# A change to a kernel

A Trainium2 kernel in raw Bass. Each change is traced through the code before it is run; then its result is given, and at the end why.

## The inputs

From the reference program:

~~~python
D_MODEL = 1024
BATCH = 1
SEQ = 128
DEPTH = 2
DEC_BATCH = 1
DEC_SEQ = 256
PAST_LEN = 128
GRID_W = 64
HEAD_DIM = 64
N_HEADS_NA = 8
WIN_ROWS = 8
WIN_COLS = 16
N_HEADS_SWA = 4
N_KV_SWA = 2
SWA_RADIUS = 128
SWA_BLOCK = 128
N_HEADS_RET = 4
RET_CHUNK = 128
CTX_Q_BLOCK = 128
WIDTH_NA = N_HEADS_NA * HEAD_DIM
WIDTH_SWA = N_HEADS_SWA * HEAD_DIM
WIDTH_KV_SWA = N_KV_SWA * HEAD_DIM
WIDTH_RET = N_HEADS_RET * HEAD_DIM
IN_SPLITS = (WIDTH_NA, WIDTH_NA, WIDTH_NA, WIDTH_SWA, WIDTH_KV_SWA, WIDTH_KV_SWA,
             WIDTH_RET, WIDTH_RET, WIDTH_RET, WIDTH_RET, D_MODEL, D_MODEL, D_MODEL)
IN_COLS = sum(IN_SPLITS)
N_GROUPS = 4
EXPERTS_PER_GROUP = 4
N_EXPERTS = N_GROUPS * EXPERTS_PER_GROUP
TOP_K_EXPERT = 2
D_EXPERT = D_MODEL // 4
ROPE_BASE = 10000.0
EPS = 1e-6
kernel_name = "hybrid_dit_natten_swa_retention_hmoe_step"
F32 = jnp.float32
~~~

The reference program's inputs, by name, type and shape:

~~~text
x_prompt: float32 [1, 128, 1024]
x_sample: float32 [1, 256, 1024]
c: float32 [1, 1024]
cache_na_k: float32 [1, 2, 8, 128, 64]
cache_na_v: float32 [1, 2, 8, 128, 64]
cache_swa_k: float32 [1, 2, 2, 128, 64]
cache_swa_v: float32 [1, 2, 2, 128, 64]
state_ret: float32 [1, 2, 2, 4, 64, 64]
c_ctx: float32 [1024]
ada_w: float32 [2, 1024, 6144]
ada_b: float32 [2, 6144]
norm1_g: float32 [2, 1024]
norm2_g: float32 [2, 1024]
w_in: float32 [2, 1024, 6144]
na_rpb: float32 [2, 8, 15, 31]
swa_sink: float32 [2, 4]
ret_decay: float32 [2, 2, 4]
ret_norm_g: float32 [2, 256]
w_br_na: float32 [2, 512, 1024]
w_br_swa: float32 [2, 256, 1024]
w_br_ret: float32 [2, 256, 1024]
w_out: float32 [2, 1024, 1024]
router_group_w: float32 [2, 1024, 4]
router_group_b: float32 [2, 4]
router_expert_w: float32 [2, 1024, 16]
router_expert_b: float32 [2, 16]
w_gate: float32 [2, 16, 1024, 256]
w_up: float32 [2, 16, 1024, 256]
w_down: float32 [2, 16, 256, 1024]
final_norm_g: float32 [1024]
~~~

## The kernel

This version passes the check below. Parts that the changes do not touch are left out, as marked.

~~~python
from contextlib import ExitStack
import numpy as np
import concourse.bass as bass
from concourse import mybir
F32 = mybir.dt.float32
F32R = mybir.dt.float32r
U32 = mybir.dt.uint32
I32 = mybir.dt.int32
ALU = mybir.AluOpType
ACT = mybir.ActivationFunctionType
AX_X = mybir.AxisListType.X
P = 128
D = 1024
DEPTH = 2
TILES = 3
TOK = TILES * P
KT = D // P
GRID_W = 64
HD = 64
# ... lines 20 to 24 left out
N_EXP, N_GRP, D_EXP = 16, 4, 256
# ... lines 26 to 28 left out
CAP = 96
EXTRA = 7
ALL_BLOCKS = N_EXP + EXTRA
# ... lines 32 to 36 left out
Z_CHUNKS = Z_COLS // CH
# ... lines 38 to 65 left out
    for item in ORDER:
        if item[0] in ("gate", "up", "down"):
# ... lines 68 to 96 left out
C_TOKEN = 1383
C_BLOCKS = 1389
C_END = 1412
# ... lines 100 to 140 left out
def build(nc, a, out):
    ctx = ExitStack()
    with ctx:
        def sb(name, shape, dtype=F32):
            return ctx.enter_context(nc.sbuf_tensor(name, shape, dtype))
        def sem(name):
            return ctx.enter_context(nc.semaphore(name))
# ... lines 148 to 152 left out
        arena = sb("arena", [P, 60 * 256])
# ... lines 154 to 171 left out
        yb = arena[0:CAP, 4096:8192].rearrange("p (b c) -> p b c", b=4)
        hgT = arena[:, 8192:8192+16*CAP].rearrange("p (b k n) -> p b k n", b=2, k=KT)
        act_t = arena[:, 9728:9728+4*CAP].rearrange("p (b c) -> p b c", b=2)
        aT = arena[:, 10112:10112+4*CAP].rearrange("p (b c) -> p b c", b=2)
        hotsum = arena[:, 4096:4144].rearrange("p (t e) -> p t e", e=16)
        e16 = arena[:, 4144:4208].rearrange("p (n e) -> p n e", e=16)
        owner = arena[:, 4208:4208 + 16 * EXTRA].rearrange("p (n e) -> p n e", e=16)
        ownerf = arena[:, 4320:4320 + EXTRA]
        r16 = arena[:, 4328:4520].rearrange("p (n t e) -> p n t e", n=4, t=TILES)
        lo = arena[:, 4520:4580].rearrange("p (t c) -> p t c", t=TILES)
        rmod = arena[:, 4608:4656].rearrange("p (t e) -> p t e", e=16)
        hot_rmod = arena[:, 4656:4752].rearrange("p (k t e) -> p k t e", k=2, e=16)
# ... lines 184 to 191 stand in the diff
        def slot_tile(slot):
            if slot < SLOTS:
                return ring[:, slot]
            n = slot - SLOTS
            at = arena[:, 10496 + 2048 * n:10496 + 2048 * (n + 1)] if n < 2 else biasT[:, 2048 * (n - 2):2048 * (n - 1)]
            return at.rearrange("p (k c) -> p k c", k=KT)
        biasT = sb("biasT", [P, HEADS_NA * BIAS_W + P])
        oT = biasT[:, 0:KT * TOK].rearrange("p (b n) -> p b n", n=TOK)
# ... lines 200 to 205 stand in the diff
        xn = work[:, 0:3072].rearrange("p (t c) -> p t c", t=TILES)
        rot = work[:, 1536:1536 + TILES * 384].rearrange("p (t c) -> p t c", t=TILES)
        rprod = work[:, 0:1536].rearrange("p (n t h i) -> p n t h i", n=4, t=2, h=6)
# ... lines 209 to 214 left out
        zT = work[:, 768:768 + KT * TOK].rearrange("p (b n) -> p b n", n=TOK)
        br_u = work[:, 0:384]
        br_w = work[:, 384:768]
        cst = sb("cst", [P, C_END])
# ... lines 219 to 232 left out
        scale = sb("scale", [P, 2, KT, 2])
# ... lines 234 to 240 left out
        zero1 = sb("zero1", [P, 1])
# ... lines 242 to 261 left out
        r1 = sb("r1", [P, 8, TILES])
# ... lines 263 to 267 left out
        ps = ctx.enter_context(nc.psum_tensor("ps", [P, 8, 512], F32))
# ... lines 269 to 280 left out
        ada_row = sem("ada_row")
# ... lines 282 to 288 left out
        gb_psum, GB = sem("gb_psum"), 8
        gb_ready = sem("gb_ready")
        x_ready, XR = sem("x_ready"), 6
# ... lines 292 to 305 left out
        quarter_done = sem("quarter_done")
        QD = 3 * (Z_CHUNKS + G_CHUNKS + 4)
        zt_dve, ZD = sem("zt_dve"), Z_CHUNKS // 4
        zt_act = sem("zt_act")
# ... lines 310 to 364 left out
        places_ready = sem("places_ready")
# ... lines 366 to 379 left out
        def down_source(l, e, q):
            wd = slot_tile(SLOT["down", l, e]).rearrange("p k c -> p (k c)").rearrange("p (j n) -> p j n", n=D)
            return wd[:, q % 2, q // 2 * 512:(q // 2 + 1) * 512]
# ... lines 383 to 396 stand in the diff
        stored = sem("stored")
        w_in = a["w_in"]
        w_br = [a["w_br_na"], a["w_br_swa"], a["w_br_ret"]]
        GROUPS = [(t, kind) for kind in range(3) for t in range(TILES)]
        SCALED = (0, 1, 2, 3, 8, 9, 13, 14)
        POSITION = [0, 2, 1, 3]
        def blocks(l, e):
            return l * N_EXP + e
        ADA_ROW = {}
        for item in ORDER:
# ... lines 407 to 417 left out
        def hi_quarter(eng, l, seg, c, q):
# ... lines 419 to 427 left out
            else:
                eng.wait_ge(quarter_done, l * QD + (3 * n + max(q - 1, 0) + 1))
            if seg == "g":
                j, k0 = q // 2, 4 * (q % 2)
                eng.activation(gate_weights(w_hi, q), ring[:, slot, k0:k0 + 4, j * P:(j + 1) * P], ACT.Copy).then_inc(whi_ready, 1)
            else:
                eng.activation(w_hi[:, q % 2], ring[:, slot, 2 * q:2 * q + 2, :], ACT.Copy).then_inc(whi_ready, 1)
        def lo_quarter(eng, l, seg, c, q):
            n = SPLIT[seg] + c
            eng.wait_ge(whi_ready, l * QUARTERS + (4 * n + q + 1))
            if seg == "g":
                j, k0 = q // 2, 4 * (q % 2)
                eng.tensor_tensor(gate_weights(w_lo, q), ring[:, SLOT[seg, l, c], k0:k0 + 4, j * P:(j + 1) * P],
                                  gate_weights(w_hi, q).bitcast(F32), ALU.subtract).then_inc(wlo_ready, 1)
            else:
                eng.tensor_tensor(w_lo[:, q % 2], ring[:, SLOT[seg, l, c], 2 * q:2 * q + 2, :], w_hi[:, q % 2].bitcast(F32),
                                  ALU.subtract).then_inc(wlo_ready, 1)
        BY_PARITY = (2, 3)
# ... lines 446 to 452 stand in the diff
            sp.dma_start(lgt[:, 0, :], a["ret_decay"].rearrange("l r h -> (l r h)").unsqueeze(0).to_broadcast([P, 16])).then_inc(init_loaded, 16)
            sp.dma_start(cst[:, :], a["consts"][:, 0:C_END]).then_inc(cst_loaded, 16)
            def source(item):
                kind, l = item[0], item[1]
                if kind == "ada":
                    first = item[2] * D + item[3] * CH
# ... lines 459 to 466 left out
                if kind == "down":
                    return a["w_down"][l, item[2]].rearrange("(j p) c -> p j c", j=2)
                return a["w_gate" if kind == "gate" else "w_up"][l, item[2]].rearrange("(p k) c -> p k c", k=KT)
            def put(item):
# ... lines 471 to 476 stand in the diff
                if item[0] == "br":
                    _, l, s = item
                    for w, k0, kn in ((0, 0, 4), (1, 4, 2), (2, 6, 2)):
                        sp.dma_start(ring[:, slot, k0:k0 + kn, :],
                                     w_br[w][l].rearrange("(k p) c -> p k c", p=P)[:, :, s * CH:(s + 1) * CH]
                                     ).then_inc(slot_loaded[slot], 16)
                elif item[0] == "down":
                    sp.dma_start(slot_tile(slot).rearrange("p k c -> p (k c)").rearrange("p (j n) -> p j n", n=D),
                                 source(item)).then_inc(slot_loaded[slot], 16)
                elif item[0] in ("z", "out"):
                    sp.dma_start(ring[:, slot].rearrange("p k c -> p (k c)").rearrange("p (k n) -> p k n", n=512),
                                 source(item)).then_inc(slot_loaded[slot], 16)
                else:
                    sp.dma_start(slot_tile(slot), source(item)).then_inc(slot_loaded[slot], 16)
            for item in ORDER:
                put(item)
                if item == ("ada", 0, 0, 3):
                    sp.dma_start(once, a["consts"][:, C_END:C_ALL]).then_inc(once_loaded, 16)
                if item[0] == "down" and item[2] == N_EXP - 1:
                    l = item[1]
                    sp.wait_ge(routed, l + 1)
                    extra = sp.value_load(extra_i[0:1, 0:1], min_val=0, max_val=EXTRA)
                    with sp.If(extra > 0):
                        sp.wait_ge(chunk_done, SEQ["down", l, N_EXP - 1] + 1)
                        for n in range(EXTRA):
                            owner_of = sp.value_load(extra_i[0:1, n + 1:n + 2], min_val=0, max_val=N_EXP - 1)
                            e = sp.snap(owner_of + l * N_EXP)
                            if n:
                                sp.wait_ge(ov_y, l * EXTRA + n)
                            for slot, name in enumerate(("w_gate", "w_up", "w_down")):
# ... lines 507 to 510 left out
                                else:
                                    sp.dma_start(ring[:, slot], w.rearrange("a (p k) c -> p (a k) c", k=KT)).then_inc(ov_w, 16)
                        sp.wait_ge(ov_y, l * EXTRA + EXTRA)
                    with sp.Else():
                        sp.sem_inc(ov_w, 16 * 3 * EXTRA)
        @block.tensor
        def _(pe):
            def loaded(item):
                pe.wait_ge(slot_loaded[SLOT[item]], LOADED[item])
            def ada_chunk(l, sec, c):
                item = ("ada", l, sec, c)
                bank = ada_bank(l, sec, c // 2)
                if c % 2 == 0 and (l, sec) != (0, 0):
                    pe.wait_ge(ada_row, ADA_ROW[l, sec] - 2 + c // 2 + (0 if (l, sec) == (0, 1) else 1))
# ... lines 525 to 530 left out
            def mod_sums(l, sec):
                m = MODS.index((l, sec))
                pe.wait_ge(ada_row, ADA_ROW[l, sec] + 1)
# ... lines 534 to 545 left out
            def broadcast_attn_gate(l, n):
                pe.wait_ge(ada_row, ADA_ROW[l, 2] + 1)
                if n:
                    pe.wait_ge(gb_ready, l * GB + n)
                at = row_of(l, 2) + n % 2 * 512
                pe.matmul(ps[:, 7, :], cst[:, C_GROUP + n // 2:C_GROUP + n // 2 + 1].to_broadcast([P, P]),
                          mrow[:, at:at + 512], start=True, stop=True).then_inc(gb_psum, 1)
            def broadcast_moe_gate(l):
                for cnd in range(2):
                    for half in range(2):
                        pe.matmul(ps[:, 4 + 2 * cnd + half, :], cst[:, C_GROUP + cnd:C_GROUP + cnd + 1].to_broadcast([P, P]),
                                  mrow[:, row_of(l, 5) + half * 512:row_of(l, 5) + (half + 1) * 512],
                                  start=True, stop=True).then_inc(gb_psum, 1)
# ... lines 559 to 583 left out
            for l in range(DEPTH):
# ... lines 585 to 713 left out
                def gate_quarter(i):
                    c, q, f = i // 4, i % 4, i // 2
                    bank = gate_bank(f)
# ... lines 717 to 810 left out
                pe.wait_ge(ada_row, ADA_ROW[(l + 1, 1) if l + 1 < DEPTH else (l, 5)] + 1)
# ... lines 812 to 837 left out
                for s in range(4):
                    for q in range(4):
# ... lines 840 to 848 left out
                        mm.then_inc(quarter_done if q < 3 else chunk_done, 1)
# ... lines 850 to 867 left out
                for t in range(TILES):
                    for before in range(t):
                        pe.matmul(ps[:, 0, 64 + 16 * t:80 + 16 * t], ones, hotsum[:, before, :], start=(before == 0), stop=False)
                    pe.matmul(ps[:, 0, 64 + 16 * t:80 + 16 * t], cst[:, C_BEFORE:C_BEFORE + P], hotsum[:, t, :],
                              start=(t == 0), stop=True)
                for t in range(TILES):
                    mm = pe.matmul(ps[:, 0, 112:128], ones, hotsum[:, t, :], start=(t == 0), stop=(t == TILES - 1))
                mm.then_inc(rank_psum, 1)
                pe.wait_ge(h2_ready, l * TILES + TILES)
# ... lines 877 to 883 stand in the diff
                def expert_inputs(src):
                    for k in range(KT):
                        mm = pe.transpose(ps[:, k // 4, (k % 4) * CAP:(k % 4 + 1) * CAP], src[:, k * P:(k + 1) * P],
                                          cst[0:CAP, C_IDENT:C_IDENT + CAP])
                    return mm
                def expert_hidden(bank, part, par, w):
                    for j in range(2):
                        for k in range(KT):
                            mm = pe.matmul(ps[:, bank, (2 * part + j) * CAP:(2 * part + j + 1) * CAP], w[:, k, j * P:(j + 1) * P],
# ... lines 893 to 900 left out
                def inputs_turned(e):
                    pe.wait_ge(xg_loaded[e % 4], l * 64 + 16 * (e // 4 + 1))
                    if e:
                        pe.wait_ge(hg_act, blocks(l, e))
                        pe.wait_ge(hg_dve, blocks(l, e))
                    expert_inputs(xg[:, e % 4, :]).then_inc(xgT_psum, 1)
                def gate_up(e):
                    pe.wait_ge(hg_act, blocks(l, e) + 1)
                    pe.wait_ge(hg_dve, blocks(l, e) + 1)
                    if e >= 2:
                        pe.wait_ge(a_made, blocks(l, e))
                    for part, name in enumerate(("gate", "up")):
                        loaded((name, l, e))
                        expert_hidden(2 + e % 2, part, e % 2, slot_tile(SLOT[name, l, e])).then_inc(chunk_done, 1)
# ... lines 915 to 922 stand in the diff
                        pe.wait_ge(down_lo, i + 1)
                        for n, (ax, wx) in enumerate(((w_hi, h_hi), (w_hi, h_lo), (w_lo, h_hi))):
                            mm = pe.matmul(ps[0:CAP, 4 + 2 * (e % 2) + half, :], a_piece(ax, e % 2)[:, j * CAP:(j + 1) * CAP],
                                           down_piece(wx, i), start=(j == 0 and n == 0), stop=(j == 1 and n == 2))
                        mm.then_inc((down_quarter, y_psum, down_quarter, chunk_done)[q], 1)
                pe.wait_ge(gb_ready, l * GB + GB)
# ... lines 929 to 931 left out
                for e in range(1, N_EXP):
                    gate_up(e)
                    if e + 1 < N_EXP:
# ... lines 935 to 942 stand in the diff
                    with pe.Fori(0, EXTRA) as n:
                        pe.wait_ge(ov_x, l * (16 * EXTRA) + n * 16 + 16)
                        expert_inputs(xg[:, 0, :]).then_inc(ov_xT, 1)
# ... lines 946 to 949 left out
                        pe.wait_ge(ov_a, l * EXTRA + n + 1)
                        expert_output(4, 0, 0, ring[:, 2])
                        expert_output(5, 1, 0, ring[:, 2]).then_inc(ov_y, 1)
                        pe.wait_ge(ov_ye, l * EXTRA + n + 1)
                with pe.Else():
                    for one in (ov_xT, ov_g, ov_y):
                        pe.sem_inc(one, EXTRA)
        @block.vector
        def _(dve):
            count = [0]
            def link(ins):
                count[0] += 1
                ins.then_inc(dve_chain, 1)
            def linked():
                dve.wait_ge(dve_chain, count[0])
            def bcast(ap, shape, axis):
                return ap.unsqueeze(axis).to_broadcast(shape)
# ... lines 967 to 978 left out
            dve.scalar_tensor_tensor(out=lg[:, :], in0=lgt[:, 0, :], scalar=0.0, in1=lgt[:, 3, :],
                                     op0=ALU.min, op1=ALU.subtract).then_inc(init_dve, 1)
# ... lines 981 to 983 left out
            dve.tensor_copy(group32[:, 0:2], cst[:, C_GROUP:C_GROUP + 2]).then_inc(group_ready, 1)
# ... lines 985 to 993 left out
            def decay(step):
                decv = dec[:, :, :, :].rearrange("p l h q -> p (l h) q")
                if step == 0:
                    dve.wait_ge(act_init, 22)
                    dve.tensor_scalar(kdec[:, :, :, :], kdec[:, :, :, :], HD ** -0.5, None, ALU.mult).then_inc(init_dve, 1)
                    dve.tensor_tensor(decv, decv, bcast(once[:, 0:128], [P, 8, P], 1), ALU.mult).then_inc(init_dve, 1)
                elif step == 1:
                    dve.tensor_tensor(back, back, bcast(once[:, 128:256], [P, 8, P], 1), ALU.mult).then_inc(init_dve, 1)
# ... lines 1002 to 1004 left out
            for l in range(DEPTH):
                def done(item):
                    dve.wait_ge(chunk_done, SEQ[item] + 1)
                def ada_rows(ll, sec, half):
                    done(("ada", ll, sec, 2 * half + 1))
                    at = row_of(ll, sec) + half * 512
                    dve.tensor_copy(mrow[:, at:at + 512], ps[:, ada_bank(ll, sec, half), :]).then_inc(ada_row, 1)
                def attn_gate_rows(n):
                    dve.wait_ge(adab_loaded, l * 64 + 32)
                    dve.wait_ge(gb_psum, l * GB + n + 1 + 1)
                    row = gb[:, n // 2, n % 2 * 512:(n % 2 + 1) * 512]
                    dve.tensor_tensor(row, row, ps[:, 7, :], ALU.add).then_inc(gb_ready, 1)
                def moe_gate_rows():
                    dve.wait_ge(adab_loaded, l * 64 + 64)
                    for n in range(4):
                        dve.wait_ge(gb_psum, l * GB + 4 + n + 1 + 1)
                        row = gb[:, n // 2, (n % 2) * 512:(n % 2 + 1) * 512]
                        dve.tensor_tensor(row, row, ps[:, 4 + n, :], ALU.add).then_inc(gb_ready, 1)
# ... lines 1023 to 1025 left out
                def modulation(ll, sec):
# ... lines 1027 to 1030 left out
                    bias = bcast(modb[:, ll, sec - sec // 3, :].rearrange("p (j b) -> p j b", b=2), [P, 4, 2, 2], 3)
# ... lines 1032 to 1376 left out
                dve.tensor_copy(loT, ps[0:20, 0, 0:TOK]).then_inc(loT_ready, 1)
# ... lines 1378 to 1383 left out
                dve.tensor_tensor(r4[:, 2], g, bcast(r1[:, 0, :], [P, TILES, 4], 2), ALU.subtract).then_inc(router_sub, 1)
# ... lines 1385 to 1398 left out
                dve.tensor_tensor(r1[:, 4, :], r1[:, 3, :], r1[:, 2, :], ALU.subtract).then_inc(router_sub, 1)
# ... lines 1400 to 1420 left out
                for n, shift_by in enumerate((1, 2, 4, 8)):
                    linked()
                    src, dst = e16[:, 1 + n % 2, :], e16[:, 2 - n % 2, :]
# ... lines 1424 to 1447 left out
                link(dve.tensor_tensor(hot_rmod, hots, bcast(rmod, [P, 2, TILES, 16], 1), ALU.mult))
                linked()
                link(dve.tensor_tensor(hots, hots, bcast(r16[:, 0], [P, 2, TILES, 16], 1), ALU.mult))
                link(dve.tensor_reduce(lane, hot_rmod, AX_X, ALU.add))
                linked()
                link(dve.tensor_reduce(slot_f[:, :, :], hots, AX_X, ALU.add))
                linked()
# ... lines 1455 to 1467 stand in the diff
                linked()
                link(dve.tensor_reduce(ownerf[:, :], owner[:, :, :], AX_X, ALU.add))
                linked()
                link(dve.tensor_scalar(ownerf[:, :], ownerf[:, :], float(N_EXP - 1), None, ALU.min))
                linked()
                link(dve.tensor_copy(extra_i[0:1, 0:1], ends[0:1, 15:16]))
                link(dve.tensor_copy(extra_i[0:1, 1:1 + EXTRA], ownerf[0:1, :]))
                linked()
# ... lines 1476 to 1482 stand in the diff
                        done(("up", l, e - 2))
                    dve.tensor_copy(hgT[:, e % 2, 4:8, :].rearrange("p k n -> p (k n)"), ps[:, 1, 0:4 * CAP]).then_inc(hg_dve, 1)
                def activated(e):
                    par = e % 2
                    dve.wait_ge(th_ready, blocks(l, e) + 1)
                    dve.scalar_tensor_tensor(out=act_t[:, par], in0=act_t[:, par], scalar=1.0, in1=ps[:, 2 + par, 0:2 * CAP],
                                             op0=ALU.add, op1=ALU.mult).then_inc(e_mul, 1)
                    dve.wait_ge(e_mul, blocks(l, e) + 1)
                    if e >= 2:
                        done(("down", l, e - 2))
                    dve.tensor_tensor(aT[:, par], act_t[:, par], ps[:, 2 + par, 2 * CAP:4 * CAP], ALU.mult).then_inc(a_made, 1)
                def down_low(e):
                    for q in range(4):
                        i = 4 * blocks(l, e) + q
                        dve.wait_ge(down_hi, i + 1)
                        dve.tensor_tensor(down_piece(h_lo, i), down_source(l, e, q), down_piece(h_hi, i).bitcast(F32),
                                          ALU.subtract).then_inc(down_lo, 1)
                def activation_low(e):
                    dve.wait_ge(a_hi_ready, blocks(l, e) + 1)
# ... lines 1502 to 1511 stand in the diff
                activation_low(0)
                for e in range(1, N_EXP):
                    down_low(e - 1)
                    activated(e)
                    if e + 1 < N_EXP:
                        inputs_copied(e + 1)
                    activation_low(e)
                    output_copied(e - 1)
                down_low(N_EXP - 1)
                output_copied(N_EXP - 1)
                dve.wait_ge(routed, l + 1)
# ... lines 1523 to 1529 stand in the diff
                        dve.scalar_tensor_tensor(out=act_t[:, 0], in0=act_t[:, 0], scalar=1.0, in1=ps[:, 2, 0:2 * CAP],
                                                 op0=ALU.add, op1=ALU.mult).then_inc(ov_m, 1)
# ... lines 1532 to 1550 stand in the diff
            dve.wait_ge(rstd_ready, DEPTH * RS + 1)
            dve.wait_ge(stored, 16)
            for t in range(TILES):
# ... lines 1554 to 1556 left out
        def _(act):
            act.dma_start(x[:, 0, :], a["x_prompt"][0]).then_inc(x_loaded, 16)
            act.dma_start(x[:, 1:3, :], a["x_sample"][0].rearrange("(t p) d -> p t d", p=P)).then_inc(x_loaded, 16)
            for ll in range(DEPTH):
# ... lines 1561 to 1563 left out
                for n in range(2):
                    act.dma_start(gain_rows[at + 16 + 16 * n:at + 32 + 16 * n, :],
                                  a["ada_b"][ll, 3 * D * n:3 * D * n + 2 * D].rearrange("(k p) -> k p", p=P)).then_inc(gains_loaded, 16)
            act.wait_ge(init_loaded, 48)
            act.activation(condt[:, :, :], condr[:, :, :], ACT.Tanh, scale=0.5).then_inc(act_init, 1)
            act.wait_ge(init_dve, 1)
            act.activation(lgt[:, 2, :], lgt[:, 1, :], ACT.Exp, scale=-1.0).then_inc(act_init, 1)
            act.wait_ge(act_init, 2)
            act.activation(lgt[:, 3, :], lgt[:, 2, :], ACT.Ln, bias=1.0).then_inc(act_init, 1)
# ... lines 1573 to 1576 left out
            def decay(step):
# ... lines 1578 to 1580 left out
                for h in range(h0, h0 + 2):
                    n = ll * 8 + h
                    act.activation(dec[:, ll, h, :], once[:, 256:384], ACT.Exp,
                                   scale=lg[:, n:n + 1]).then_inc(act_init, 1)
                    act.activation(back[:, ll * 4 + h, :], once[:, 384:512], ACT.Exp,
                                   scale=lg[:, n + 4:n + 5]).then_inc(act_init, 1)
            act.wait_ge(x_loaded, 32)
            def squares(ready, by_tile=False):
                for t in range(TILES):
                    act.wait_ge(x_ready, ready - (TILES - 1 - t if by_tile else 0))
# ... lines 1591 to 1594 left out
            for l in range(DEPTH):
                def done(item):
                    act.wait_ge(chunk_done, SEQ[item] + 1)
                squares(l * XR + 1, l > 0)
                def norm(which):
                    act.wait_ge(mod_ready, MODS.index((l, 3 * which + 1)) + 1)
                    for k in range(1, KT, 2):
                        act.wait_ge(xT_psum, l * XT + 8 * which + k + 1)
                        for c, (n0, n1) in enumerate(((0, P), (P, TOK))):
                            act.activation(hT[:, k, n0:n1], ps[:, k, n0:n1], ACT.Identity, scale=scale[:, which, k, c:c + 1],
                                           bias=shift[:, which, k, c:c + 1]).then_inc(hT_act, 1)
                        if which == 0:
# ... lines 1607 to 1609 left out
                            act.activation(h_hi[:, 2 * r:2 * r + 2, :], hT[:, 2 * r:2 * r + 2, :], ACT.Copy).then_inc(split_hi, 1)
# ... lines 1611 to 1613 left out
                for c in range(Z_CHUNKS):
                    for q in range(4):
# ... lines 1616 to 1619 left out
                        if c == 9 and q == 3:
                            act.wait_ge(zt_act, l * ZD + 3)
                            act.activation(rot[:, 0, 0:256].rearrange("p (ha hb i) -> p hb ha i", ha=2, hb=2),
                                           zt[:, 0, QS:QS + 256].rearrange("p (hb ha i) -> p hb ha i", ha=2, hb=2), ACT.Copy).then_inc(rot_act, 1)
                            act.activation(rot[:, 0, 256:384], zt[:, 0, KS:KS + P], ACT.Copy).then_inc(rot_act, 1)
                        if q == 1 and c and c % 4 == 0:
                            done(("z", l, c - 1))
                            act.activation(zt[:, :, (c - 2) * CH:c * CH], ps[:, 3:6, :], ACT.Copy).then_inc(zt_act, 1)
                done(("z", l, Z_CHUNKS - 1))
                act.activation(zt[:, :, (Z_CHUNKS - 2) * CH:Z_COLS], ps[:, 3:6, :], ACT.Copy).then_inc(zt_act, 1)
                for q in range(2):
                    hi_quarter(act, l, "g", 0, q)
                for u in range(1, TP, 2):
# ... lines 1633 to 1637 left out
                    act.activation(qkT[:, v, :], ps[:, u % 8, 0:TOK], ACT.Copy,
                                   scale=HD ** -0.5 if v in SCALED else 1.0).then_inc(t_act, 1)
                def exp(g, j):
# ... lines 1641 to 1644 left out
                    act.activation(sbuf_s[:, g % 2, j, 0:w], sbuf_s[:, g % 2, j, 0:w], ACT.Exp,
                                   bias=nmx[:, g % 2, j:j + 1], accum_out=den[:, g % 2, j:j + 1]).then_inc(exp_ready, 1)
# ... lines 1647 to 1655 left out
                def gate(f):
# ... lines 1657 to 1662 left out
                    act.activation(gate_tile(f), ps[:, gate_bank(f), 0:TOK], ACT.Tanh, scale=0.5).then_inc(gate_ready, 1)
# ... lines 1664 to 1687 left out
                act.activation(tgr, zt[:, :, GR:GR + 256], ACT.Tanh, scale=0.5).then_inc(tgr_ready, 1)
# ... lines 1689 to 1691 left out
                for j in range(1, KT, 2):
                    act.wait_ge(ot_psum, l * KT + j + 1)
                    act.activation(oT[:, j, :], ps[:, j, 0:TOK], ACT.Copy).then_inc(ot_act, 1)
                hi_quarter(act, l, "out", 0, 0)
                for j in range(KT):
                    act.wait_ge(zT_ready, l * 8 + j + 1)
                    act.activation(h_hi[:, j, :], zT[:, j, :], ACT.Copy).then_inc(z_hi, 1)
# ... lines 1699 to 1705 left out
                for t in range(TILES):
                    act.wait_ge(x_ready, l * XR + 2 + t)
                    squares_of_half(1, t).then_inc(ssq_ready, 1)
                norm(1)
                for t in range(TILES):
                    act.wait_ge(h2_psum, l * TILES + t + 1)
                    act.activation(xn[:, t, :].rearrange("p (k h q) -> p k h q", k=KT, h=2),
                                   ps[:, 2 + 2 * t:4 + 2 * t, :].rearrange("p h (q k) -> p k h q", k=KT), ACT.Copy).then_inc(h2_ready, 1)
# ... lines 1714 to 1716 left out
                act.activation(r1[:, 4, :], r1[:, 4, :], ACT.Exp).then_inc(router_exp, 1)
                def inputs_copied(e):
                    act.wait_ge(xgT_psum, blocks(l, e) + 1)
                    if e >= 2:
                        done(("up", l, e - 2))
                    act.activation(hgT[:, e % 2, 0:4, :].rearrange("p k n -> p (k n)"), ps[:, 0, 0:4 * CAP],
                                   ACT.Copy).then_inc(hg_act, 1)
                def piece_read(i):
# ... lines 1725 to 1727 left out
                    elif q == 1:
                        act.wait_ge(y_psum, b + 1)
                    else:
                        done(("down", b // N_EXP, b % N_EXP))
                def down_high(e):
                    act.wait_ge(slot_loaded[SLOT["down", l, e]], LOADED["down", l, e])
                    for q in range(4):
                        i = 4 * blocks(l, e) + q
                        if i >= l * 4 * N_EXP + DQ:
                            piece_read(i - DQ)
                        act.activation(down_piece(h_hi, i), down_source(l, e, q), ACT.Copy).then_inc(down_hi, 1)
                def activation_high(e):
                    act.wait_ge(a_made, blocks(l, e) + 2)
                    act.activation(a_piece(w_hi, e % 2), aT[:, e % 2], ACT.Copy).then_inc(a_hi_ready, 1)
                def gate_tanh(e):
                    if e >= 2:
# ... lines 1744 to 1754 stand in the diff
                activation_high(0)
                for e in range(1, N_EXP):
                    down_high(e - 1)
                    gate_tanh(e)
# ... lines 1759 to 1767 stand in the diff
                    act.wait_ge(y_stored[0], l * Y_STORES[0] + Y_STORES[0])
                    with act.Fori(0, EXTRA) as n:
                        row = act.snap(n * CAP + N_EXP * CAP)
                        act.wait_ge(ov_g, l * EXTRA + n + 1)
                        act.activation(act_t[:, 0], ps[:, 2, 0:2 * CAP], ACT.Tanh, scale=0.5).then_inc(ov_t, 1)
                        act.wait_ge(ov_ye, l * EXTRA + n + 1)
                        act.dma_start(a["ys"][bass.ds(row, CAP)], yb[:, 0, :]).then_inc(ov_ys, 16)
                        act.wait_ge(ov_ys, l * (16 * EXTRA) + n * 16 + 16)
# ... lines 1776 to 1784 stand in the diff
            def root(n, ready, src, mid, dst, width, mean, signal):
                pool.wait_ge(*ready)
                pool.tensor_scalar(mid[:, :], src[:, 0:width], 1.0 / mean, EPS, ALU.mult, ALU.add).then_inc(pool_step, 1)
                pool.wait_ge(pool_step, n)
                pool.tensor_tensor(dst[:, :], mid[:, :], mhalf[:, 0:width], ALU.pow).then_inc(signal, 1)
            pool.wait_ge(init_dve, 1)
            def small(l):
# ... lines 1792 to 1809 left out
                for dst, src in loads:
                    pool.dma_start(dst, src).then_inc(small_loaded, 16)
# ... lines 1812 to 1820 left out
            for l in range(DEPTH):
# ... lines 1822 to 1825 left out
                pool.wait_ge(x_ready, l * XR + 1)
# ... lines 1827 to 1833 left out
                pool.wait_ge(zt_dve, l * ZD + ZD + 1)
                pool.wait_ge(zt_act, l * ZD + ZD + 1)
# ... lines 1836 to 1843 left out
                if l == 0:
                    fill = BLOCKS - N_EXP * CAP // P
                    pool.dma_start(a["ys"][N_EXP * CAP:BLOCKS * P].rearrange("(b p) d -> p b d", p=P),
                                   x[:, 0:1, :].to_broadcast([P, fill, D])).then_inc(filled, 16)
# ... lines 1848 to 1866 left out
                extra = pool.value_load(extra_i[0:1, 0:1], min_val=0, max_val=EXTRA)
                with pool.If(extra < 1):
                    for n in range(EXTRA):
# ... lines 1870 to 1879 stand in the diff
                        pool.dma_start(rows, yb[:, b % 4, :]).then_inc(y_stored[b % 4], 16)
                    if b + 4 < N_EXP:
                        pool.wait_ge(xgT_psum, l * N_EXP + b + 1)
                        load_block(b + 4)
                with pool.If(extra > 0):
                    for n in range(EXTRA):
                        if n:
                            pool.wait_ge(ov_xT, l * EXTRA + n)
                        tokens = token_i[0:CAP, N_EXP + n:N_EXP + n + 1]
# ... lines 1889 to 1891 left out
                for i in range(4):
                    pool.wait_ge(y_stored[i], l * Y_STORES[i] + Y_STORES[i])
                for t in range(TILES):
                    for k in range(2):
                        pool.indirect_dma_start(yg[:, k, t], None, a["ys"],
                                                bass.IndirectOffsetOnAxis(ap=slot_i[:, k, t:t + 1], axis=0)).then_inc(yg_loaded[t], 16)
            pool.dma_start(fing, a["final_norm_g"].unsqueeze(0).to_broadcast([P, D])).then_inc(stored, 16)
# ... lines 1899 to 1928 left out
~~~

## The check

Each version is built for the chip and then run in the instruction-level simulator with its race detector on. The run must end, and the outputs must be finite and agree with the reference within bounds. A version can fail by a data race, a semaphore race, a deadlock, NaN or inf, wrong values, a read of memory that it has not written, or a refusal by the build. The simulator fills memory that was never written with NaN and refuses most reads of bytes that still belong to an earlier tile.

## Change 1, to the kernel above

~~~diff
--- before.py
+++ after.py
@@ -184,8 +184,10 @@
         lane = arena[:, 4752:4758].rearrange("p (k t) -> p k t", k=2)
         first = arena[:, 4758:4764].rearrange("p (k t) -> p k t", k=2)
         at_lane = arena[:, 4768:4768 + 6 * CAP].rearrange("p (k t n) -> p k t n", k=2, t=TILES)
-        at_block = arena[:, 5536:5536 + 6 * ALL_BLOCKS].rearrange("p (k t n) -> p k t n", k=2, t=TILES)
-        loT = arena[0:20, 5700:5700 + TOK]
+        at_block = arena[:, 5536:5536 + 12 * ALL_BLOCKS].rearrange("p (kt v n) -> p kt v n", v=2, n=ALL_BLOCKS)
+        loT = arena[0:20, 6144:6144 + TOK]
+        slot_w = arena[0:CAP, 14656:14656 + ALL_BLOCKS]
+        slot_ctx = arena[0:CAP, 14688:14688 + ALL_BLOCKS]
         spare = arena[0:1, 14592:14592 + 4 * EXTRA]
         yg = arena[:, 0:6144].rearrange("p (k t c) -> p k t c", k=2, t=TILES)
         ring = sb("ring", [P, SLOTS, KT, CH])
@@ -200,6 +202,7 @@
         tgr = biasT[:, 3072:3840].rearrange("p (t c) -> p t c", t=TILES)
         gb = sb("gb", [P, 2, D])
         mrow = sb("mrow", [P, 2 * D])
+        slot_gate = mrow[0:CAP, :].rearrange("p (b c) -> p b c", b=2)
         work = sb("work", [P, 15 * 256])
         sbuf_s = work[:, 0:3072].rearrange("p (g h c) -> p g h c", g=2, h=4)
         pT = work[:, 3072:3840].rearrange("p (b c) -> p b c", b=2)
@@ -383,14 +386,13 @@
         e_mul = sem("e_mul")
         a_made = sem("a_made")
         y_psum = sem("y_psum")
-        y_act = sem("y_act")
-        y_dve = sem("y_dve")
+        y_first = sem("y_first")
+        y_second = sem("y_second")
         y_stored = [sem(f"y_stored{i}") for i in range(4)]
         Y_STORES = (4 * 16, 4 * 16, 4 * 16, 5 * 16)
         yg_loaded = [sem(f"yg_loaded{i}") for i in range(TILES)]
-        y1_scaled = sem("y1_scaled")
         ov_w, ov_x, ov_xT, ov_hg, ov_g = sem("ov_w"), sem("ov_x"), sem("ov_xT"), sem("ov_hg"), sem("ov_g")
-        ov_t, ov_m, ov_a = sem("ov_t"), sem("ov_m"), sem("ov_a")
+        ov_t, ov_m, ov_a, ov_b = sem("ov_t"), sem("ov_m"), sem("ov_a"), sem("ov_b")
         ov_y, ov_ye, ov_ys = sem("ov_y"), sem("ov_ye"), sem("ov_ys")
         dve_chain = sem("dve_chain")
         fin_ready = sem("fin_ready")
@@ -446,7 +448,7 @@
         block = ctx.enter_context(nc.Block())
         @block.sync
         def _(sp):
-            for one in (x_ready, ada_row, zt_dve, zt_act, gb_psum, a_made, y_act, y_dve, quarter_done):
+            for one in (x_ready, ada_row, zt_dve, zt_act, gb_psum, a_made, y_first, y_second, quarter_done):
                 sp.sem_inc(one, 1)
             sp.dma_start(condr[:, 0, :], a["c_ctx"].rearrange("(p k) -> p k", k=KT)).then_inc(init_loaded, 16)
             sp.dma_start(condr[:, 1, :], a["c"][0].rearrange("(p k) -> p k", k=KT)).then_inc(init_loaded, 16)
@@ -471,6 +473,8 @@
                 if EARLIER[item]:
                     sp.wait_ge(chunk_done, SEQ[EARLIER[item]] + 1)
                 slot = SLOT[item]
+                if item[0] == "z" and item[1] and item[2] == 1:
+                    sp.wait_ge(yg_loaded[TILES - 1], item[1] * 32)
                 if item == ("gate", item[1], 0):
                     sp.wait_ge(chunk_done, SEQ["br", item[1], 3] + 1)
                     sp.wait_ge(br_read, item[1] * 8 + 8)
@@ -877,7 +881,8 @@
                 pe.wait_ge(places_ready, l * 2 + 2)
                 for k in range(2):
                     for t in range(TILES):
-                        mm = pe.matmul(ps[0:CAP, 0, 128:128 + ALL_BLOCKS], at_lane[:, k, t, :], at_block[:, k, t, :],
+                        mm = pe.matmul(ps[0:CAP, 0, 128:128 + 2 * ALL_BLOCKS], at_lane[:, k, t, :],
+                                       at_block[:, k * TILES + t].rearrange("p v n -> p (v n)"),
                                        start=(k == 0 and t == 0), stop=(k == 1 and t == TILES - 1))
                 mm.then_inc(token_psum, 1)
                 broadcast_moe_gate(l)
@@ -915,8 +920,8 @@
                 def down(e):
                     pe.wait_ge(a_lo_ready, blocks(l, e) + 1)
                     if e >= 2:
-                        pe.wait_ge(y_act, blocks(l, e))
-                        pe.wait_ge(y_dve, blocks(l, e))
+                        pe.wait_ge(y_first, blocks(l, e))
+                        pe.wait_ge(y_second, blocks(l, e))
                     for q in range(4):
                         half, j = q // 2, q % 2
                         i = 4 * blocks(l, e) + q
@@ -935,8 +940,8 @@
                         inputs_turned(e + 1)
                     down(e - 1)
                 down(N_EXP - 1)
-                pe.wait_ge(y_act, l * N_EXP + N_EXP + 1)
-                pe.wait_ge(y_dve, l * N_EXP + N_EXP + 1)
+                pe.wait_ge(y_first, l * N_EXP + N_EXP + 1)
+                pe.wait_ge(y_second, l * N_EXP + N_EXP + 1)
                 pe.wait_ge(routed, l + 1)
                 extra = pe.value_load(extra_i[0:1, 0:1], min_val=0, max_val=EXTRA)
                 with pe.If(extra > 0):
@@ -1455,13 +1460,15 @@
                 link(dve.tensor_tensor(first, slot_f[:, :, :], lane, ALU.subtract))
                 linked()
                 tokens6 = [P, 2 * TILES, ALL_BLOCKS]
-                link(dve.tensor_tensor(at_block.rearrange("p k t n -> p (k t) n"), bcast(cst[:, C_BLOCKS:C_BLOCKS + ALL_BLOCKS], tokens6, 1),
+                link(dve.tensor_tensor(at_block[:, :, 1], bcast(cst[:, C_BLOCKS:C_BLOCKS + ALL_BLOCKS], tokens6, 1),
                                        bcast(first.rearrange("p k t -> p (k t)"), tokens6, 2), ALU.is_equal))
                 dve.tensor_tensor(at_lane.rearrange("p k t n -> p (k t) n"), bcast(cst[:, C_LANE:C_LANE + CAP], [P, 2 * TILES, CAP], 1),
                                   bcast(lane.rearrange("p k t -> p (k t)"), [P, 2 * TILES, CAP], 2), ALU.is_equal).then_inc(places_ready, 1)
                 linked()
-                dve.tensor_tensor(at_block.rearrange("p k t n -> p (k t) n"), at_block.rearrange("p k t n -> p (k t) n"),
-                                  bcast(cst[:, C_TOKEN:C_TOKEN + 2 * TILES], tokens6, 2), ALU.mult).then_inc(places_ready, 1)
+                link(dve.tensor_tensor(at_block[:, :, 0], at_block[:, :, 1], bcast(cst[:, C_TOKEN:C_TOKEN + 2 * TILES], tokens6, 2), ALU.mult))
+                linked()
+                dve.tensor_tensor(at_block[:, :, 1], at_block[:, :, 1], bcast(r1[:, 6:8, :].rearrange("p k t -> p (k t)"), tokens6, 2),
+                                  ALU.mult).then_inc(places_ready, 1)
                 link(dve.tensor_copy(slot_i[:, :, :], slot_f[:, :, :]))
                 link(dve.tensor_tensor(owner[:, :, :], bcast(cst[:, C_IOTA:C_IOTA + EXTRA], [P, EXTRA, 16], 2),
                                        bcast(ends, [P, EXTRA, 16], 1), ALU.is_ge))
@@ -1476,7 +1483,19 @@
                 dve.tensor_copy(extra_i[0:1, 1 + EXTRA:2 + EXTRA], ends[0:1, 15:16]).then_inc(routed, 1)
                 dve.wait_ge(token_psum, l + 1)
                 dve.tensor_copy(token_i[0:CAP, :], ps[0:CAP, 0, 128:128 + ALL_BLOCKS]).then_inc(tokens_ready, 1)
+                link(dve.tensor_copy(slot_w, ps[0:CAP, 0, 128 + ALL_BLOCKS:128 + 2 * ALL_BLOCKS]))
+                link(dve.tensor_scalar(slot_ctx, ps[0:CAP, 0, 128:128 + ALL_BLOCKS], P - 0.5, None, ALU.is_lt))
                 moe_gate_rows()
+                dve.wait_ge(gb_ready, l * GB + GB)
+                link(dve.tensor_tensor(gb[:, 0, :], gb[:, 0, :], gb[:, 1, :], ALU.subtract))
+                linked()
+                def block_gate(b):
+                    return dve.scalar_tensor_tensor(out=slot_gate[:, b % 2], in0=gb[0:CAP, 0, :], scalar=slot_ctx[:, b:b + 1],
+                                                    in1=gb[0:CAP, 1, :], op0=ALU.mult, op1=ALU.add)
+                def gated(dst, b, half, bank):
+                    return dve.scalar_tensor_tensor(out=dst[:, half * 512:(half + 1) * 512], in0=ps[0:CAP, bank, :],
+                                                    scalar=slot_w[:, b:b + 1], in1=slot_gate[:, b % 2, half * 512:(half + 1) * 512],
+                                                    op0=ALU.mult, op1=ALU.mult)
                 def inputs_copied(e):
                     dve.wait_ge(xgT_psum, blocks(l, e) + 1)
                     if e >= 2:
@@ -1502,10 +1521,14 @@
                     dve.tensor_tensor(a_piece(w_lo, e % 2), aT[:, e % 2], a_piece(w_hi, e % 2).bitcast(F32),
                                       ALU.subtract).then_inc(a_lo_ready, 1)
                 def output_copied(e):
-                    done(("down", l, e))
+                    link(block_gate(e))
+                    dve.wait_ge(y_psum, blocks(l, e) + 1)
                     if e >= 4:
                         dve.wait_ge(y_stored[e % 4], l * Y_STORES[e % 4] + 16 * (e // 4))
-                    dve.tensor_copy(yb[:, e % 4, 512:D], ps[0:CAP, 5 + 2 * (e % 2), :]).then_inc(y_dve, 1)
+                    linked()
+                    gated(yb[:, e % 4], e, 0, 4 + 2 * (e % 2)).then_inc(y_first, 1)
+                    done(("down", l, e))
+                    gated(yb[:, e % 4], e, 1, 5 + 2 * (e % 2)).then_inc(y_second, 1)
                 inputs_copied(0)
                 activated(0)
                 inputs_copied(1)
@@ -1523,7 +1546,7 @@
                 extra = dve.value_load(extra_i[0:1, 0:1], min_val=0, max_val=EXTRA)
                 with dve.If(extra > 0):
                     dve.wait_ge(y_stored[0], l * Y_STORES[0] + Y_STORES[0])
-                    with dve.Fori(0, EXTRA) as n:
+                    for n in range(EXTRA):
                         dve.wait_ge(ov_xT, l * EXTRA + n + 1)
                         dve.tensor_copy(hgT[:, 0].rearrange("p (b k) n -> p b (k n)", b=2), ps[:, 0:2, 0:4 * CAP]).then_inc(ov_hg, 1)
                         dve.wait_ge(ov_t, l * EXTRA + n + 1)
@@ -1532,19 +1555,19 @@
                         dve.wait_ge(ov_m, l * EXTRA + n + 1)
                         dve.tensor_tensor(aT[:, 0], act_t[:, 0], ps[:, 2, 2 * CAP:4 * CAP], ALU.mult).then_inc(ov_a, 1)
                         dve.wait_ge(ov_y, l * EXTRA + n + 1)
-                        dve.tensor_copy(yb[:, 0].rearrange("p (h c) -> p h c", h=2), ps[0:CAP, 4:6, :]).then_inc(ov_ye, 1)
+                        block_gate(N_EXP + n).then_inc(ov_b, 1)
+                        dve.wait_ge(ov_b, l * 2 * EXTRA + 2 * n + 1)
+                        gated(yb[:, 0], N_EXP + n, 0, 4).then_inc(ov_b, 1)
+                        dve.wait_ge(ov_b, l * 2 * EXTRA + 2 * n + 2)
+                        gated(yb[:, 0], N_EXP + n, 1, 5).then_inc(ov_ye, 1)
                         dve.wait_ge(ov_ys, l * (16 * EXTRA) + n * 16 + 16)
                 with dve.Else():
                     for one in (ov_hg, ov_m, ov_a, ov_ye):
                         dve.sem_inc(one, EXTRA)
-                dve.wait_ge(gb_ready, l * GB + GB)
+                    dve.sem_inc(ov_b, 2 * EXTRA)
                 for t in range(TILES):
                     dve.wait_ge(yg_loaded[t], l * 32 + 32)
-                    dve.wait_ge(y1_scaled, l * TILES + t + 1)
-                    link(dve.scalar_tensor_tensor(out=yg[:, 0, t], in0=yg[:, 1, t], scalar=r1[:, 7, t:t + 1], in1=yg[:, 0, t],
-                                                  op0=ALU.mult, op1=ALU.add))
-                    linked()
-                    link(dve.tensor_tensor(yg[:, 0, t], yg[:, 0, t], gb[:, min(t, 1), :], ALU.mult))
+                    link(dve.tensor_tensor(yg[:, 0, t], yg[:, 0, t], yg[:, 1, t], ALU.add))
                     linked()
                     dve.tensor_tensor(x[:, t, :], x[:, t, :], yg[:, 0, t], ALU.add).then_inc(x_ready, 1)
                 dve.wait_ge(x_ready, l * XR + XR + 1)
@@ -1744,11 +1767,6 @@
                         act.wait_ge(a_made, blocks(l, e))
                     done(("up", l, e))
                     act.activation(act_t[:, e % 2], ps[:, 2 + e % 2, 0:2 * CAP], ACT.Tanh, scale=0.5).then_inc(th_ready, 1)
-                def output_copied(e):
-                    act.wait_ge(y_psum, blocks(l, e) + 1)
-                    if e >= 4:
-                        act.wait_ge(y_stored[e % 4], l * Y_STORES[e % 4] + 16 * (e // 4))
-                    act.activation(yb[:, e % 4, 0:512], ps[0:CAP, 4 + 2 * (e % 2), :], ACT.Copy).then_inc(y_act, 1)
                 inputs_copied(0)
                 gate_tanh(0)
                 inputs_copied(1)
@@ -1759,9 +1777,7 @@
                     if e + 1 < N_EXP:
                         inputs_copied(e + 1)
                     activation_high(e)
-                    output_copied(e - 1)
                 down_high(N_EXP - 1)
-                output_copied(N_EXP - 1)
                 act.wait_ge(routed, l + 1)
                 extra = act.value_load(extra_i[0:1, 0:1], min_val=0, max_val=EXTRA)
                 with act.If(extra > 0):
@@ -1776,9 +1792,6 @@
                 with act.Else():
                     act.sem_inc(ov_t, EXTRA)
                     act.sem_inc(ov_ys, 16 * EXTRA)
-                for t in range(TILES):
-                    act.wait_ge(yg_loaded[t], l * 32 + 32)
-                    act.activation(yg[:, 0, t], yg[:, 0, t], ACT.Identity, scale=r1[:, 6, t:t + 1], bias=zero1[:, 0:1]).then_inc(y1_scaled, 1)
             squares(DEPTH * XR + 1, True)
         @block.gpsimd
         def _(pool):
@@ -1870,10 +1883,10 @@
                         pool.dma_start(spare[:, 4 * n:4 * n + 4], a["consts"][0:1, 0:4]).then_inc(ov_x, 16)
                 for b in range(N_EXP):
                     rows = a["ys"][b * CAP:(b + 1) * CAP]
-                    pool.wait_ge(y_act, l * N_EXP + b + 2)
+                    pool.wait_ge(y_first, l * N_EXP + b + 2)
                     if b == N_EXP - 1:
                         pool.dma_start(rows[:, 0:512], yb[:, b % 4, 0:512]).then_inc(y_stored[b % 4], 16)
-                    pool.wait_ge(y_dve, l * N_EXP + b + 2)
+                    pool.wait_ge(y_second, l * N_EXP + b + 2)
                     if b == N_EXP - 1:
                         pool.dma_start(rows[:, 512:D], yb[:, b % 4, 512:D]).then_inc(y_stored[b % 4], 16)
                     else:
~~~

### Trace

1. The diff in order.
 - `at_block` doubles to 276 columns (5536 to 5812), `loT` moves to 6144, and `slot_w` and `slot_ctx` are new at 14656 and 14688. `slot_gate` is new over `mrow`.
 - Semaphores: `y_act`/`y_dve` become `y_first`/`y_second`, `y1_scaled` goes, `ov_b` arrives. The initial increments follow the new names.
 - SP gains a wait on `yg_loaded[2]` before z chunk 1 of layer 1.
 - The token matmul widens to 46 columns.
 - DVE builds a token half and a weight half, reads the result into `slot_w`/`slot_ctx`, changes `gb` in place, and does both output halves with gating.
 - The DVE overflow loop is unrolled. The final combine becomes one add per tile.
 - ACT loses its output copy and its `yg` scaling. Pool's waits are renamed.

2. Arena. `at_block` ends at 5536 + 12*23 = 5812, below the new `loT` (6144 to 6528), and both lie in `yb`'s range 4096:8192. `slot_w` covers 14656 to 14679 and `slot_ctx` 14688 to 14711. `spare` ends at 14620, the expert tiles end at 14592, and the arena ends at 15360. Other arena names on lines 154 to 171 are left out, so no printed name collides during the expert phase.

3. `at_block` values. `at_block[:, :, 1]` gets the one-hot, `linked()`, the token product goes into `[:, :, 0]`, `linked()`, then the weight product overwrites `[:, :, 1]`. The in-place write therefore follows the read of the one-hot. `places_ready` still gets two increments per layer, and PE waits `l * 2 + 2`. Who writes `r1[:, 6:8]`? That write is not printed. Everything after line 1455 up to the combine is shown without such a write, so it lies in the left-out lines before it, ahead of several `linked()` waits on the same queue.

4. Matmul. The moving operand is `[P, 46]`, contiguous. Output columns 128 to 174 fit the bank, and rank sums end at 128. The stationary operand has 96 columns. The six products accumulate from one start. An empty lane gives token 0 and weight 0, so its gated row is finite.

5. Suspicion: `tokens_ready` is raised before `slot_w` and `slot_ctx` are read from bank 0. Could PE's transposes for expert 0 overwrite columns 0 to 384 of that bank? Pool may gather `xg` early. PE, however, issues `broadcast_moe_gate` into banks 4 to 7 and then holds at `pe.wait_ge(gb_ready, l * GB + GB)`, before the expert work. The last `gb_ready` increment belongs to `moe_gate_rows()`, issued on DVE after both reads. The Trainium skill's PSUM page describes the Vector queue as strict FIFO. The hold closes this one, with the calls on 929 to 931 unseen but following the wait.

6. `slot_gate` over `mrow`. PE reads row 5 in `broadcast_moe_gate`, and DVE has waited for all four `gb_psum` increments before `block_gate(0)`. Is a next-layer row still needed? PE waits for row `(l + 1, 1)` at line 811, ahead of the MoE, with `(l, 5)` as the last-layer form, which points to that row being the last one made before MoE. Sums issued before the gate broadcast are finished once `gb_psum` arrives, because matmuls complete in order. The row lines 812 to 837 are left out. Row `(l + 1, 2)` is written later by DVE itself, over the whole 128 partitions.

7. `gb`. The wait at `l * GB + GB` counts four attention plus four MoE increments. The subtraction is linked and waited for. `block_gate` gives (g0 - g1)*ctx + g1, hence g0 for tokens below 127.5, which is tile 0, as `min(t, 1)` chose before. Both SBUF inputs start at partition 0. `gated` has one PSUM tensor, a `[96, 1]` pointer and one SBUF tensor, which the Vector engine accepts.

8. Output counts. `y_first` starts at 1. Before `down(2)` in layer 0 PE needs 2, met by block 0. At e = 9 it needs 9, met by block 7. The tail needs 17, met by block 15. Layer 1 adds 16. Pool for b = 0 needs 2 and for b = 15 needs 17. DVE reads bank 4 or 6 after `y_psum` while PE fills 5 or 7, which are separate banks. `yb[:, e % 4]` reuse is guarded by `y_stored` before both halves; at e = 4 it needs 16.

9. Order on DVE and possible cycle. In trip e it does `activation_low(e)`, then `output_copied(e - 1)`. PE's `down(e - 1)` needs `y_first` of block e - 3, made in DVE trip e - 2. `down_low(e - 1)` precedes it in the same DVE trip. No cycle arises, and ACT now has one fewer wait.

10. Waits that left ACT: `y_psum`, `y_stored`, `yg_loaded`. Does reuse of `a_piece(w_hi, e % 2)` rest on them? `activation_high(e)` waits for `a_made` of e, and DVE's `activated(e)` waits `done(("down", l, e - 2))` first. `h_hi` reuse keeps `piece_read`. In the next layer ACT starts with `squares`, which waits for `x_ready`, behind every block.

11. Overflow loop. `ov_b` rises twice per n: waits 2n + 1 and 2n + 2, for n = 0: 1, 2; for n = 6: 13, 14. Layer 1 starts at 14, and `Else` adds 14. `ov_ye` stands for both halves. Block index 22 fits 23 columns. No `link` sits in the branch, so the chain count agrees on both paths.

12. The new SP wait. `yg_loaded[2]` reaches 32 after layer 0's two gathers. Could SP stop before a down tile that those gathers need? `chunk_done` is a single count compared with `SEQ`, so `ORDER` has to match PE's consumption order, and layer-1 z chunks come after layer 0's downs. SP holds nothing the gathers need.

13. Combine. Rows in `ys` already carry weight and gate, so yg0 + yg1 is the former sum. The add is linked before `x` takes it, after `yg_loaded[t]` at `l * 32 + 32`.

14. Weighing. No certain fault appears. The riskiest new access is the late bank-0 read for `slot_w` and `slot_ctx`, closed by PE's `gb_ready` wait. Residual doubt is in unseen arena neighbours of `loT` and in the `mrow` lifetime. The version is expected to pass.

Verdict before the run: it passes the check (chance of passing: 81 in 100).

### Result

The version passed the check. It also gave the right result on a Trainium2 chip.

## Why change 1 passed

A near version deadlocked:

~~~text
DeadlockException: Deadlock detected!
simulate(): machine quiescent with 55 timeline(s) still parked — deadlock:
  core 0 I-11375: parked on SemWait { wait: SyncWait { sync_type: semaphore, id: 128, ant_name: Some("x_ready"), wait_mode: sem_ge_imm, wait_value: Some(5), wait_reg: None }, receive_overhead_ns: 8 }
  core 0 I-12515: parked on SemWait { wait: SyncWait { sync_type: semaphore, id: 128, ant_name: Some("x_ready"), wait_mode: sem_ge_imm, wait_value: Some(7), wait_reg: None }, receive_overhead_ns: 35 }
[cut]
~~~

From that version to this one:

~~~diff
--- before.py
+++ after.py
@@ -393,5 +393,5 @@
         yg_loaded = [sem(f"yg_loaded{i}") for i in range(TILES)]
         ov_w, ov_x, ov_xT, ov_hg, ov_g = sem("ov_w"), sem("ov_x"), sem("ov_xT"), sem("ov_hg"), sem("ov_g")
-        ov_t, ov_m, ov_a = sem("ov_t"), sem("ov_m"), sem("ov_a")
+        ov_t, ov_m, ov_a, ov_b = sem("ov_t"), sem("ov_m"), sem("ov_a"), sem("ov_b")
         ov_y, ov_ye, ov_ys = sem("ov_y"), sem("ov_ye"), sem("ov_ys")
         dve_chain = sem("dve_chain")
@@ -1491,6 +1491,6 @@
                 linked()
                 def block_gate(b):
-                    link(dve.scalar_tensor_tensor(out=slot_gate[:, b % 2], in0=gb[0:CAP, 0, :], scalar=slot_ctx[:, b:b + 1],
-                                                  in1=gb[0:CAP, 1, :], op0=ALU.mult, op1=ALU.add))
+                    return dve.scalar_tensor_tensor(out=slot_gate[:, b % 2], in0=gb[0:CAP, 0, :], scalar=slot_ctx[:, b:b + 1],
+                                                    in1=gb[0:CAP, 1, :], op0=ALU.mult, op1=ALU.add)
                 def gated(dst, b, half, bank):
                     return dve.scalar_tensor_tensor(out=dst[:, half * 512:(half + 1) * 512], in0=ps[0:CAP, bank, :],
@@ -1522,5 +1522,5 @@
                                       ALU.subtract).then_inc(a_lo_ready, 1)
                 def output_copied(e):
-                    block_gate(e)
+                    link(block_gate(e))
                     dve.wait_ge(y_psum, blocks(l, e) + 1)
                     if e >= 4:
@@ -1556,8 +1556,8 @@
                         dve.tensor_tensor(aT[:, 0], act_t[:, 0], ps[:, 2, 2 * CAP:4 * CAP], ALU.mult).then_inc(ov_a, 1)
                         dve.wait_ge(ov_y, l * EXTRA + n + 1)
-                        block_gate(N_EXP + n)
-                        linked()
-                        link(gated(yb[:, 0], N_EXP + n, 0, 4))
-                        linked()
+                        block_gate(N_EXP + n).then_inc(ov_b, 1)
+                        dve.wait_ge(ov_b, l * 2 * EXTRA + 2 * n + 1)
+                        gated(yb[:, 0], N_EXP + n, 0, 4).then_inc(ov_b, 1)
+                        dve.wait_ge(ov_b, l * 2 * EXTRA + 2 * n + 2)
                         gated(yb[:, 0], N_EXP + n, 1, 5).then_inc(ov_ye, 1)
                         dve.wait_ge(ov_ys, l * (16 * EXTRA) + n * 16 + 16)
@@ -1565,4 +1565,5 @@
                     for one in (ov_hg, ov_m, ov_a, ov_ye):
                         dve.sem_inc(one, EXTRA)
+                    dve.sem_inc(ov_b, 2 * EXTRA)
                 for t in range(TILES):
                     dve.wait_ge(yg_loaded[t], l * 32 + 32)
~~~

The easiest place to break was the overflow branch. `link` adds to a Python counter while the program is built, but `dve_chain` rises only if the instruction executes. The deciding rule comes from the code: instructions under `with dve.If(extra > 0):` must not enter that count unless `Else` repays them.

The near version had `link(dve.scalar_tensor_tensor(...))` inside `block_gate` and `link(gated(yb[:, 0], N_EXP + n, 0, 4))`. These give 2 links over 7 trips, so 14 per layer. With no overflow, `Else` raised other semaphores but not `dve_chain`. After the first combine add, `linked()` would then wait for 14 increments that never come.

The message shows `x_ready` waits of 5 and 7. The count starts at 1, and the attention steps are waited for up to 4, so 5 is tile 0 of layer 0's combine. DVE likely parked just before it; its own line is cut.

This version has `block_gate` return the instruction. Only `link(block_gate(e))` in the main path enters the chain. The branch uses `ov_b`, and `dve.sem_inc(ov_b, 2 * EXTRA)` repays it. Which branch the passing run took is not shown, so the taken branch counts as not run.

The trace in hindsight. Step 11 decided it: "No `link` sits in the branch, so the chain count agrees on both paths", with 2 increments times 7 trips matching the 14 in `Else`. Step 14 ranked the bank-0 read above this risk.

Step 9 is false where it says "ACT now has one fewer wait". The removed `output_copied` held two wait lines, on `y_psum` and, from e = 4, `y_stored`. The no-cycle finding stands.

Steps 2, 3, 6 and 12 rested in part on left-out lines: arena neighbours, the writer of `r1[:, 6:8]`, the `mrow` lifetime, and `ORDER`. The result settles these doubts for the run made; the overflow path stays not run where it was not taken.

To carry over. When a change moves instructions counted by a build-time chain into a runtime branch, check that every path raises the semaphore by the number the builder counted, or that the branch uses a semaphore of its own repaid in the other arm.
